# Hybrid trunk layer: gated convolution, window pooling, merged projections, RMS norm

A Trainium2 kernel in Tile, and a series of changes to it. Each change is traced through the code, then its result is given.

The kernel works on transposed activations and splits the fp32 operands of `gemm` into a high and a low `F32R` part, so that `gemm` accumulates three matmuls per contraction block in PSUM. The projections named in `BLOCKS` run as plain products, and the pairs named in `ORDER` run as seven half-size products each in `seven`. Vector work for the pooling windows and the convolution taps waits in `todo`; `fill` issues it as the modelled tensor time `clock["pe"]` advances, and `defer` holds stores back until a later `step`. On-chip tiles rotate through the tags `slot`, `z`, `ws`, `wop`, `bank2` and the small `st` tags, while intermediates pass through DRAM tiles. Tile places the semaphores, and `tc.manual_schedule` lists all five engines, so each one keeps the order of the code.

## The inputs

The reference program's inputs, by name, type and shape:

~~~text
x_prompt: float32 [1, 1024, 1024]
x_sample: float32 [8, 8, 1024]
state_conv: float32 [1, 8, 30, 1024]
state_pool: float32 [1, 8, 15, 1024]
meta_tokens: float32 [16, 1024]
norm_g: float32 [1, 1024]
w_in: float32 [1, 1024, 7168]
conv_w: float32 [1, 31, 1024]
conv_b: float32 [1, 1024]
ln_g: float32 [1, 1024]
ln_b: float32 [1, 1024]
w_conv_out: float32 [1, 1024, 1024]
w_pool_mix: float32 [1, 4, 256, 256]
pool_scale: float32 [1, 1024]
w_pool_out: float32 [1, 1024, 1024]
w_out: float32 [1, 1024, 1024]
final_g: float32 [1024]
~~~

## The kernel

This version passes the check below.

~~~python
from collections import deque
from contextlib import ExitStack
import concourse.bass as bass
import concourse.tile as tile
from concourse import mybir
from concourse._compat import with_exitstack
F32 = mybir.dt.float32
F32R = mybir.dt.float32r
AF = mybir.ActivationFunctionType
ALU = mybir.AluOpType
AX = mybir.AxisListType
P = 128
D = 1024
NK = D // P
NQ = NK // 2
META = 16
SEQ = 1024
TP = META + SEQ
DB, DS = 8, 8
TS = DB * DS
TALL = TP + TS
N1 = TALL // 3
T2 = TALL - META
CW = 31
CB = CW - 1
PB = 15
HM, HP, HS = META // 2, SEQ // 2, TS // 2
HT = HM + HP + HS
H2 = HP + HS
UNITS1 = ((0, HT // 2), (HT // 2, HT))
UNITS2 = ((HM, HM + H2 // 2), (HM + H2 // 2, HT))
UNITS3 = ((0, H2 // 2), (H2 // 2, H2))
ES = CB + DS
PS = PB + DS
WINDOWS = (2, 4, 8, 16)
RMS_EPS = 1e-6
LN_EPS = 1e-5
NSLOT, NWS, NOP, NZ = 34, 10, 6, 11
WARM = 8
NX = 6
BLOCKS = "g0 v0 p6 p7 g1 v1"
ORDER = "g1 v1 g2 v2 g3 v3 q0 q1 q2 q3 b0 b1 b2 b3 a0 a1 a2 a3 s0 s1 s2 s3"
LEAD_LOAD, LEAD_SUM, LEAD_SPLIT = 8, 5, 4
T_PRODUCT = 3.0
ON_DVE = ("q4",)
def t_op(n):
    return 0.22 + n / 960
VG, GG, SG, PG, PSG, GAG, GBG = (8 * i for i in range(7))
OFF_NG, OFF_CB, OFF_LG, OFF_LB, OFF_PS, OFF_CW = 0, 8, 16, 24, 32, 40
NPAR = 40 + NK * CW
@with_exitstack
def hybrid_trunk_kernel(
    ctx: ExitStack,
    tc: tile.TileContext,
    xT: bass.AP,
    xres: bass.AP,
    sconv: bass.AP,
    spool: bass.AP,
    par: bass.AP,
    fg: bass.AP,
    idn: bass.AP,
    w_in: bass.AP,
    w_co: bass.AP,
    w_mix: bass.AP,
    w_po: bass.AP,
    w_out: bass.AP,
    y_prompt: bass.AP,
    y_sample: bass.AP,
    o_cp: bass.AP,
    o_pp: bass.AP,
    o_cs: bass.AP,
    o_ps: bass.AP,
):
    nc = tc.nc
    act, dve, pe, pool, sp = nc.scalar, nc.vector, nc.tensor, nc.gpsimd, nc.sync
    const = ctx.enter_context(tc.tile_pool(name="const", bufs=1))
    wp = ctx.enter_context(tc.tile_pool(name="wp", bufs=1))
    sl = ctx.enter_context(tc.tile_pool(name="sl", bufs=NSLOT))
    sm = ctx.enter_context(tc.tile_pool(name="sm", bufs=2))
    dram = ctx.enter_context(tc.tile_pool(name="dram", bufs=1, space=bass.MemoryType.DRAM))
    ps2 = ctx.enter_context(tc.tile_pool(name="ps2", bufs=4, space=bass.MemoryType.PSUM))
    def slot(name, shape=(T2,), dt=F32):
        return sl.tile([P, *shape], dt, tag="slot", name=name, bufs=NSLOT)
    def bank2(name):
        return ps2.tile([P, 2, 512], F32, tag="bank2", name=name, bufs=4)
    ctx.enter_context(tc.manual_schedule(engines={e.engine for e in (act, dve, pe, pool, sp)}))
    pv = const.tile([P, NPAR], F32, name="pv")
    ones32 = slot("ones32", (P,))
    ones = const.tile([P, P], F32R, name="ones")
    pool.memset(ones32, 1.0 / D)
    pool.tensor_copy(ones, ones32)
    def col(off, i):
        return pv[:, off + i : off + i + 1]
    def split(dst_h, dst_l, src):
        act.copy(dst_h, src)
        dve.tensor_tensor(dst_l, src, dst_h.bitcast(F32), ALU.subtract)
    def split_dma(dst_h, dst_l, src):
        act.copy(dst_h, src)
        act.mul(dst_l, dst_h.bitcast(F32), -1.0)
        pool.dma_start(out=dst_l, in_=src, accum_op=ALU.add)
    def half_raw(name):
        return wp.tile([P, NQ, P], F32, tag="ws", name=name, bufs=NWS)
    def op_tile(name, shape):
        return wp.tile([P, *shape], F32R, tag="wop", name=name, bufs=NOP)
    def half(name, n=HT, dt=F32):
        return wp.tile([P, n], dt, tag="z", name=name, bufs=NZ, padded_shape=[P, HT])
    def half2(name, n):
        return half(name, n).rearrange("p (a b) -> p a b", a=2)
    def v3(ap, n):
        return ap.rearrange("p (a b) -> p a b", b=n)
    def gemm(out, w, xs, units, ks, first, last):
        for k in ks:
            for i, (a, b) in enumerate(((0, 0), (0, 1), (1, 0))):
                for u, (lo, hi) in enumerate(units):
                    pe.matmul(
                        out[:, u, : hi - lo],
                        w(k, a),
                        xs(k, b)[:, lo:hi],
                        start=first and k == ks[0] and i == 0,
                        stop=last and k == ks[-1] and i == 2,
                        skip_group_check=True,
                    )
    due = []
    clock = {"pe": 0.0, "dve": 0.0, "step": 0}
    def defer(steps, run):
        due.append((clock["step"] + steps, run))
    def step(us):
        clock["step"] += 1
        clock["pe"] += us
        for x in [x for x in due if x[0] <= clock["step"]]:
            due.remove(x)
            x[1]()
    def refine(r, a, t):
        dve.tensor_tensor(t, r, r, ALU.mult)
        dve.scalar_tensor_tensor(t, t, -0.5, a, ALU.mult, ALU.mult)
        dve.scalar_tensor_tensor(r, t, 1.5, r, ALU.add, ALU.mult)
    def totals(s, n, name):
        return total_products(total_parts(s, n, name), n, name)
    def total_parts(s, n, name):
        hl = [slot(f"sum{x}_{name}", (2, n), F32R) for x in "hl"]
        split(hl[0], hl[1], s)
        return hl
    def total_products(hl, n, name):
        out = slot(f"total_{name}", (2, n))
        for half in range(2):
            ps = bank2(f"pt{half}_{name}")
            for u in range(2):
                c = slice(u * n // 2, (u + 1) * n // 2)
                for i in range(2):
                    pe.matmul(ps[:, u, : n // 2], ones, hl[i][:, half, c], start=(i == 0), stop=(i == 1))
            act.copy(v3(out[:, half], n // 2), ps[:, :, : n // 2])
        return out
    def inv_root(a, n, eps, name):
        r, t = slot(f"ir_{name}", (2, n)), slot(f"it_{name}", (2, n))
        dve.tensor_scalar(t, a, eps, None, ALU.add)
        act.activation(r, t, AF.Ln)
        act.activation(r, r, AF.Exp, scale=-0.5)
        act.activation(t, r, AF.Square)
        dve.scalar_tensor_tensor(t, a, eps, t, ALU.add, ALU.mult)
        dve.tensor_scalar(t, t, -0.5, 1.5, ALU.mult, ALU.add)
        dve.tensor_tensor(r, r, t, ALU.mult)
        return r
    xs = [slot(f"x{k}", (2, HT)) for k in range(NK)]
    xg = [[slot(f"xg{h}{k}", (2, HT), F32R) for k in range(NK)] for h in range(2)]
    def scale_x(k, h, c):
        src = xs[k][:, h, c]
        hi, lo = xg[h][k][:, 0, c], xg[h][k][:, 1, c]
        act.mul(hi, src, col(OFF_NG, k))
        dve.scalar_tensor_tensor(lo, src, col(OFF_NG, k), hi.bitcast(F32), ALU.mult, ALU.subtract)
    warm = bank2("warm")
    for _ in range(WARM):
        pe.matmul(warm[:, 0, :P], ones32, ones32, start=True, stop=True)
    NF = 4
    d_raw = dram.tile([NK, P, 2, HT], F32, name="d_raw")
    w_raw = [[half_raw(f"raw_p{i}{b}") for b in range(2)] for i in range(NX)]
    ws = []
    for i in range(NX):
        ws.append([op_tile(f"w{s}_p{i}", (NK, P)) if i < 3 else slot(f"w{s}_p{i}", (NK, P), F32R) for s in "hl"])
    full = slice(0, HT)
    x_cuts = {0: [slice(*u) for u in UNITS1]}
    cuts = ((0, 1), (1, NQ), (NQ, NK))
    def raw_part(i, lo, hi):
        return w_raw[i][lo // NQ][:, lo % NQ : (hi - 1) % NQ + 1]
    def load_first(i, lo, hi):
        sp.dma_start(out=raw_part(i, lo, hi), in_=w_in[PG + i][:, lo:hi])
    def split_first(i, lo, hi):
        split(ws[i][0][:, lo:hi], ws[i][1][:, lo:hi], raw_part(i, lo, hi))
    def load_x(k, h, c):
        sp.dma_start(out=xs[k][:, h, c], in_=xT[k, :, h * HT + c.start : h * HT + c.stop])
    for lo, hi in cuts:
        load_first(0, lo, hi)
        if lo == 0:
            sp.dma_start(out=pv, in_=par)
        for c in x_cuts.get(lo, [full]):
            load_x(lo, 0, c)
        for i in range(1, NF):
            load_first(i, lo, hi)
        for k in range(lo + 1, hi):
            load_x(k, 0, full)
    for i in range(NF, NX):
        for lo in (0, NQ):
            load_first(i, lo, lo + NQ)
    for k in range(NK):
        load_x(k, 1, full)
    def keep_raw(j, h, ps):
        z = half(f"rawp{j}{h}")
        act.copy(v3(z, HT // 2), ps[:, :, : HT // 2])
        act.dma_start(out=d_raw[j][:, h], in_=z)
    def plain(out, w, h, ks):
        gemm(
            out,
            lambda k, s: w[s][:, k],
            lambda k, s: xg[h][k][:, s],
            UNITS1,
            ks,
            ks[0] == 0,
            ks[-1] == NK - 1,
        )
    every = tuple(range(NK))
    outs = [bank2(f"pp{i}0") for i in range(NF)]
    for lo, hi in cuts:
        for i in range(NF):
            split_first(i, lo, hi)
            if i == 0:
                for c in x_cuts.get(lo, [full]):
                    scale_x(lo, 0, c)
        for k in range(lo + 1, hi):
            scale_x(k, 0, full)
        for k in range(lo, hi):
            for i in range(NF):
                plain(outs[i], ws[i], 0, (k,))
    xsum = slot("xsum", (2, HT))
    for i in range(NF, NX):
        for lo in (0, NQ):
            split_first(i, lo, lo + NQ)
    for k in range(NK):
        scale_x(k, 1, full)
    def squares(ks):
        for k in ks:
            if k == 0:
                act.activation(xsum, xs[0], AF.Square)
            else:
                sq = slot(f"xsq{k}", (2, HT))
                act.activation(sq, xs[k], AF.Square)
                dve.tensor_tensor(xsum, xsum, sq, ALU.add)
    squares((0, 1))
    for i in range(NF):
        keep_raw(i, 0, outs[i])
    for i in range(NF, NX):
        ps = bank2(f"pp{i}0")
        plain(ps, ws[i], 0, every)
        outs.append(ps)
    squares((2, 3, 4, 5, 6, 7))
    for i in range(NF, NX):
        keep_raw(i, 0, outs[i])
    def plain1(i):
        outs[i] = bank2(f"pp{i}1")
        plain(outs[i], ws[i], 1, every)
    plain1(0)
    xtot = totals(xsum, HT, "x")
    rms = inv_root(xtot, HT, RMS_EPS, "x")
    keep_raw(0, 1, outs[0])
    hx = [[], []]
    def split_x(h, ks, how):
        for k in ks:
            t = slot(f"hx{h}{k}", (2, HT), F32R)
            how(t[:, 0], t[:, 1], xs[k][:, h])
            hx[h].append(t)
    def norm_x(ks):
        for k in ks:
            dve.scalar_tensor_tensor(xs[k], xs[k], col(OFF_NG, k), rms, ALU.mult, ALU.mult)
            split_x(0, (k,), split)
    plain1(1)
    keep_raw(1, 1, outs[1])
    plain1(2)
    norm_x((0,))
    keep_raw(2, 1, outs[2])
    norm_x((1, 2, 3))
    plain1(3)
    keep_raw(3, 1, outs[3])
    norm_x((4, 5, 6))
    plain1(4)
    keep_raw(4, 1, outs[4])
    norm_x((7,))
    split_x(1, (0, 1), split)
    plain1(5)
    keep_raw(5, 1, outs[5])
    split_x(1, (2, 3, 4, 5, 6, 7), split)
    todo = deque()
    def spend(n, count=1):
        clock["dve"] += count * t_op(n)
    def push(group, soon=False):
        todo.insert(1 if soon and todo else len(todo), deque(group))
    def fill(until=None):
        while todo and (until is None or clock["dve"] < until):
            if not todo[0]:
                todo.popleft()
                continue
            cost, run = todo[0].popleft()
            clock["dve"] += cost
            run()
    class Block:
        def __init__(self, src, name):
            self.name, self.src = name, src
        def load(self):
            self.raw = [half_raw(f"raw{b}_{self.name}") for b in range(2)]
            for b in range(2):
                sp.dma_start(out=self.raw[b], in_=self.src[:, b * NQ : (b + 1) * NQ])
        def split(self, how=split_dma):
            self.op = []
            for b in range(2):
                o = op_tile(f"w{b}_{self.name}", (2, NQ, P))
                how(o[:, 0], o[:, 1], self.raw[b])
                self.op.append(o)
        def __call__(self, k, s):
            return self.op[k // NQ][:, s, k % NQ]
    class Weights:
        def __init__(self, src, name):
            self.name = name
            a, b, c, d = (x[:, i * NQ : (i + 1) * NQ] for x in src for i in range(2))
            self.src = {"a": ("a", a), "q3": ("c", c), "q2": ("d", d), "b": ("b", b)}
            self.raw, self.op = {}, {}
        def load(self, what):
            if what in self.src:
                key, src = self.src[what]
                self.raw[key] = half_raw(f"{key}_{self.name}")
                sp.dma_start(out=self.raw[key], in_=src)
        def sum(self, what):
            sums = {"q3": (("q3", "a", "c"),), "q2": (("q1", "c", "d"), ("q2", "q1", "a")), "q4": (("q4", "q2", "b"),)}
            for key, x, y in sums.get(what, ()):
                self.raw[key] = half_raw(f"{key}_{self.name}")
                dve.tensor_tensor(self.raw[key], self.raw[x], self.raw[y], ALU.add)
                spend(512)
        def split(self, what):
            o = op_tile(f"wo{what}_{self.name}", (2, NQ, P))
            if what in ON_DVE:
                split(o[:, 0], o[:, 1], self.raw[what])
                spend(512)
            else:
                split_dma(o[:, 0], o[:, 1], self.raw[what])
            self.op[what] = o
    queue = []
    def prepare(t):
        for lead, f in (
            (LEAD_LOAD, Weights.load),
            (LEAD_SUM, Weights.sum),
            (LEAD_SPLIT, Weights.split),
        ):
            if 0 <= t + lead < len(queue):
                w, what = queue[t + lead]
                f(w, what)
    def product(out, w, t, units, first, last):
        prepare(clock["t"])
        gemm(out, lambda k, s: w[:, s, k], lambda k, s: t[k][:, s], units, tuple(range(NQ)), first, last)
        clock["t"] += 1
        step(T_PRODUCT)
    def seven(w, units, put):
        n = units[0][1] - units[0][0]
        name = w.name
        def product_of(out, what, t, first, last):
            product(out, w.op.pop(what), t_ops[t], units, first, last)
        def keep(what):
            z = half2(f"{what}_{name}", 2 * n)
            act.copy(z, x[:, :, :n])
            return z
        x = bank2(f"px_{name}")
        product_of(x, "a", "11", True, False)
        yield
        v = bank2(f"pv_{name}")
        product_of(v, "q3", "T3", True, False)
        yield
        y = bank2(f"py_{name}")
        act.copy(y[:, :, :n], x[:, :, :n])
        fill(clock["pe"])
        product_of(x, "q2", "T2", False, False)
        c2 = keep("c2")
        fill(clock["pe"])
        product_of(y, "b", "21", False, True)
        put(0, 0, y[:, :, :n])
        fill(clock["pe"])
        product_of(x, "q1", "T1", False, False)
        c4 = keep("c4")
        fill(clock["pe"])
        yield
        fill(clock["pe"] - t_op(2 * n))
        dve.scalar_tensor_tensor(c4, v[:, :, :n], -1.0, c4, ALU.mult, ALU.subtract)
        spend(2 * n)
        product_of(x, "q4", "22", False, True)
        put(0, 1, x[:, :, :n])
        yield
        fill(clock["pe"])
        product_of(v, "d", "T4", False, True)
        put(1, 1, c4)
        yield
        dve.scalar_tensor_tensor(c2, v[:, :, :n], -1.0, c2, ALU.mult, ALU.subtract)
        spend(2 * n)
        put(1, 0, c2)
        fill(clock["pe"])
    d_pool, d_q, d_sga, d_sgb, d_sa, d_c, d_tb = (
        dram.tile([NK, P, 2, H2], F32, name=f"d_{x}") for x in ("pool", "q", "sga", "sgb", "sa", "c", "tb")
    )
    st = ctx.enter_context(tc.tile_pool(name="st", bufs=2))
    def parts(z):
        return z[:, :HM], z[:, HM : HM + HP], z[:, HM + HP :]
    def parts4(z):
        return z[:, :HM], z[:, HM : HM + HP], v3(z[:, HM + HP :], DS)
    lraw = {}
    def pool_load(j):
        if j < NK:
            lraw[j] = [half(f"lraw{j}{h}") for h in range(2)]
            for h in range(2):
                sp.dma_start(out=lraw[j][h], in_=d_raw[j][:, h])
            lraw[j].append(st.tile([P, DB, PB], F32, tag="pst", name=f"pst{j}", bufs=3))
            sp.dma_start(out=lraw[j][2], in_=spool[j])
    def pool_work(j):
        w = WINDOWS[j // 2]
        cur = []
        def start():
            e = slot(f"pe{j}", (TP,))
            es = st.tile([P, DB, PS], F32, tag="pes", name=f"pes{j}", bufs=2)
            cur.extend((e, es, e, es))
            stage = lraw[j][2]
            for h in range(2):
                dst = (
                    e[:, h * HM : (h + 1) * HM],
                    e[:, META + h * HP : META + (h + 1) * HP],
                    es[:, h * DB // 2 : (h + 1) * DB // 2, PB:],
                )
                for o, r, f in zip(dst, parts4(lraw[j][h]), parts4(rms[:, h])):
                    if j < NX:
                        dve.tensor_tensor(o, r, f, ALU.mult)
                    else:
                        dve.tensor_copy(o, r)
            pool.tensor_copy(es[:, :, :PB], stage)
            pool.tensor_copy(stage, es[:, :, DS:])
            defer(2, lambda: sp.dma_start(out=o_pp[j], in_=e[:, TP - PB : TP]))
            defer(1, lambda: sp.dma_start(out=o_ps[j], in_=stage))
        def window(d):
            lo = 2 * d - 1
            s, ss = cur[2:]
            cur[2] = slot(f"pw{j}_{d}", (TP,))
            cur[3] = st.tile([P, DB, PS], F32, tag="pws", name=f"pws{j}_{d}")
            dve.tensor_tensor(cur[2][:, lo:], s[:, lo:], s[:, lo - d : TP - d], ALU.add)
            dve.tensor_tensor(cur[3][:, :, lo:], ss[:, :, lo:], ss[:, :, lo - d : PS - d], ALU.add)
        def last():
            e, es, s, ss = cur
            o = slot(f"pool{j}", (2, H2))
            dve.scalar_tensor_tensor(
                o[:, :, :HP], v3(s[:, META:], HP), 1.0 / w, v3(e[:, META:], HP), ALU.mult, ALU.subtract
            )
            for h in range(2):
                c = slice(h * DB // 2, (h + 1) * DB // 2)
                dve.scalar_tensor_tensor(
                    v3(o[:, h, HP:], DS), ss[:, c, PB:], 1.0 / w, es[:, c, PB:], ALU.mult, ALU.subtract
                )
            defer(1, lambda: sp.dma_start(out=d_pool[j], in_=o))
        work = [(0.0, lambda: pool_load(j + 1)), (2 * (t_op(HP) + 0.5), start)]
        d = 1
        while d < w:
            work.append((t_op(TP) + t_op(DB * PS), lambda d=d: window(d)))
            d *= 2
        work.append((t_op(SEQ) + t_op(TS), last))
        return work
    def flat(z):
        return z.rearrange("p a b -> p (a b)")
    def gate_pair(i, base, name, func, dst, keep=None, n=H2):
        def put(b, h, z):
            o = z
            if not b:
                o = half2(f"z{name}{i}{b}{h}", n)
            act.activation(o, z, func)
            if keep is None:
                act.dma_start(out=dst[2 * i + b][:, h], in_=flat(o))
            else:
                keep[2 * i + b, h] = flat(o)
        return [(w_in[base + 2 * i], w_in[base + 2 * i + 1], f"{name}{i}", UNITS2 if n == H2 else UNITS1, put)]
    glu_gate, pool_gate = {}, {}
    def value_pair(i):
        def put(b, h, z):
            glu(2 * i + b, h, glu_gate.pop((2 * i + b, h)), z)
            if (b, h) in ((0, 1), (1, 0)):
                Conv(2 * i + b)
        return [(w_in[VG + 2 * i], w_in[VG + 2 * i + 1], f"v{i}", UNITS1, put)]
    csum = []
    d_e = dram.tile([NK, P, CB + TP], F32, name="d_e")
    d_es = dram.tile([NK, P, DB, DS], F32, name="d_es")
    zeros = const.tile([P, CB], F32, name="zeros")
    pool.memset(zeros, 0.0)
    for i in range(NK):
        sp.dma_start(out=d_e[i][:, :CB], in_=zeros)
    class Conv:
        fetched, keep = [], False
        def __init__(self, i):
            self.i = i
            work = [(t_op(SEQ) if k else 0.75, lambda k=k: self.taps(k)) for k in range(CW)]
            work.insert(20, (0.0, self.join))
            work.insert(0, (0.0, self.sample_load))
            work += [(1.5, lambda b=b: self.sample(b)) for b in range(0, DB, 2)]
            push(work + [(0.0, self.store)])
            chunks.append(self)
            Conv.more()
        @staticmethod
        def more():
            for x in chunks:
                if len(Conv.fetched) < 2 and not hasattr(x, "e"):
                    Conv.fetched.append(x)
                    x.fetch()
        def fetch(self):
            i = self.i
            e = self.e = slot(f"ce{i}", (CB + TP,))
            sp.dma_start(out=e, in_=d_e[i])
            defer(3, lambda: sp.dma_start(out=o_cp[i], in_=e[:, TP : TP + CB]))
        def sample_load(self):
            i = self.i
            self.state = st.tile([P, DB, CB], F32, tag="cst", name=f"cst{i}", bufs=1)
            self.new = st.tile([P, DB, DS], F32, tag="csn", name=f"csn{i}", bufs=1)
            sp.dma_start(out=self.state, in_=sconv[i])
            sp.dma_start(out=self.new, in_=d_es[i])
        def join(self):
            i, state = self.i, self.state
            es = self.es = st.tile([P, DB, ES], F32, tag="ces", name=f"ces{i}", bufs=1)
            pool.tensor_copy(es[:, :, :CB], state)
            pool.tensor_copy(es[:, :, CB:], self.new)
            pool.tensor_copy(state, es[:, :, DS:])
            defer(1, lambda: sp.dma_start(out=o_cs[i], in_=state))
        def taps(self, k):
            i = self.i
            wk = col(OFF_CW, i * CW + k)
            s = v3(self.e[:, META + k : TP + k], HP)
            if k == 0:
                self.c = slot(f"c{i}", (2, H2))
            c = self.c[:, :, :HP]
            if k == 0:
                dve.tensor_scalar(c, s, wk, col(OFF_CB, i), ALU.mult, ALU.add)
            else:
                dve.scalar_tensor_tensor(c, s, wk, c, ALU.mult, ALU.add)
        def sample(self, b):
            i = self.i
            wk = pv[:, OFF_CW + i * CW : OFF_CW + (i + 1) * CW].unsqueeze(1).to_broadcast([P, DS, CW])
            tap = half(f"tap{i}{b}", 2 * DS * CW).rearrange("p (b t k) -> p b t k", b=2, t=DS)
            for b2 in range(2):
                src = self.es[:, b + b2, : DS + CW - 1]
                win = bass.AP(src.tensor, src.offset, [src.ap[0], [1, DS], [1, CW]])
                dve.tensor_tensor(tap[:, b2], win, wk, ALU.mult)
            cs = self.c[:, :, HP:]
            o = cs[:, b // 4, b % 4 * DS : (b % 4 + 2) * DS]
            dve.tensor_reduce(o, tap.rearrange("p b t k -> p (b t) k"), AX.X, ALU.add)
            if b == DB - 2:
                dve.tensor_scalar(cs, cs, col(OFF_CB, i), None, ALU.add)
        def store(self):
            Conv.fetched.remove(self)
            Conv.more()
            self.stored = not Conv.keep
            if self.stored:
                defer(2, self.put)
        def put(self):
            c = self.__dict__.pop("c")
            sp.dma_start(out=d_c[self.i], in_=c)
            if not csum:
                csum.append(dram.tile([P, 2, H2], F32, name="d_csum"))
                sp.dma_start(out=csum[0], in_=c)
            else:
                pool.dma_start(out=csum[0], in_=c, accum_op=ALU.add)
    chunks = []
    def glu(i, h, z, ps):
        dve.tensor_tensor(v3(z, HT // 2), ps, v3(z, HT // 2), ALU.mult)
        spend(HT)
        m, p, s = parts4(z)
        def out():
            lo = CB + META + h * HP
            sp.dma_start(out=d_e[i][:, lo : lo + HP], in_=p)
            sp.dma_start(out=d_e[i][:, CB + h * HM : CB + (h + 1) * HM], in_=m)
            sp.dma_start(out=d_es[i][:, h * DB // 2 : (h + 1) * DB // 2], in_=s)
        defer(1, out)
    sg = {}
    def put_block(kind, i, h, ps):
        if kind == "p":
            z = half(f"zp{i}{h}")
            act.copy(v3(z, HT // 2), ps)
            act.dma_start(out=d_raw[i][:, h], in_=z)
        elif kind == "g":
            sg[h] = half(f"zg{i}{h}")
            act.activation(v3(sg[h], HT // 2), ps, AF.Sigmoid)
        else:
            glu(i, h, sg.pop(h), ps)
    base = {"p": PG, "g": GG, "v": VG}
    blocks = [(b[0], int(b[1])) for b in BLOCKS.split()]
    ops = [Block(w_in[base[kind] + i], f"{kind}{i}") for kind, i in blocks]
    ops[0].load()
    ops[1].load()
    ops[0].split(split)
    t_ops = {"11": hx[0][:NQ], "21": hx[0][NQ:], "22": hx[1][NQ:]}
    def make_t(k, how):
        xa, xb = xs[k], xs[NQ + k]
        s3, s1, s2, s4 = (half(f"ts{i}{k}") for i in (3, 1, 2, 4))
        dve.tensor_tensor(s3, xb[:, 1], xa[:, 1], ALU.subtract)
        dve.tensor_tensor(s1, xa[:, 0], xa[:, 1], ALU.subtract)
        dve.scalar_tensor_tensor(s2, s1, -1.0, xb[:, 1], ALU.mult, ALU.subtract)
        dve.scalar_tensor_tensor(s4, s2, -1.0, xb[:, 0], ALU.mult, ALU.subtract)
        spend(HT, 4)
        for name, src in (("T3", s3), ("T2", s2), ("T1", s1), ("T4", s4)):
            t = slot(f"t{name}{k}", (2, HT), F32R)
            t_ops.setdefault(name, []).append(t)
            how(t[:, 0], t[:, 1], src)
    steps = {
        "g": lambda i: gate_pair(i, GG, "g", AF.Sigmoid, None, glu_gate, HT),
        "v": value_pair,
        "q": lambda i: gate_pair(i, PSG, "q", AF.Silu, None, pool_gate),
        "b": lambda i: gate_pair(i, GBG, "b", AF.Sigmoid, d_sgb),
        "a": lambda i: gate_pair(i, GAG, "a", AF.Sigmoid, d_sga),
        "s": lambda i: gate_pair(i, SG, "s", AF.Silu, d_sa),
    }
    pairs = []
    for name in ORDER.split():
        for r1, r2, name, units, put in steps[name[0]](int(name[1])):
            w = Weights((r1, r2), name)
            pairs.append((w, seven(w, units, put)))
    queue.append((pairs[0][0], "a"))
    for n, (w, _) in enumerate(pairs):
        queue += [(w, x) for x in ("q3", "q2", "b", "q1")]
        if n + 1 < len(pairs):
            queue.append((pairs[n + 1][0], "a"))
        queue += [(w, x) for x in ("q4", "d")]
    def of_half(t):
        return v3(t, H2 // 2)
    def fetch_half(src, h, name):
        t = half(f"{name}{h}", H2)
        sp.dma_start(out=t, in_=src[:, h])
        return t
    def gemm_half(name, w, xs, h, nk):
        ps = bank2(f"{name}{h}")
        gemm(ps, w, lambda k, s: xs[k][h][:, s], UNITS3, tuple(range(nk)), True, True)
        return ps[:, :, : H2 // 2]
    def operand(name, src, how):
        o = slot(name, (2, H2), F32R)
        how(o[:, 0], o[:, 1], src)
        return o
    class Mix:
        def __init__(self, g):
            self.g = g
            self.raw, self.x = {}, {}
        def load(self, h):
            for k in range(2):
                self.raw[k, h] = fetch_half(d_pool[2 * self.g + k], h, f"lp{2 * self.g + k}")
        def load_w(self):
            g = self.g
            self.wraw = half_raw(f"mraw{g}")
            sp.dma_start(out=self.wraw.rearrange("p k c -> p (k c)"), in_=w_mix[g].rearrange("p k c -> p (k c)"))
        def split_w(self):
            self.w = op_tile(f"m{self.g}", (2, 2, 2 * P))
            split(self.w[:, 0], self.w[:, 1], self.wraw.rearrange("p (k a) c -> p k (a c)", k=2))
            spend(512)
            del self.wraw
        def split(self, h):
            for k in range(2):
                self.x[k, h] = operand(f"px{2 * self.g + k}{h}", self.raw.pop((k, h)), split)
                spend(H2)
        def part(self, h, i):
            j = 2 * self.g + i
            ps = gemm_half(
                f"pmix{j}",
                lambda k, s: self.w[:, s, k, i * P : (i + 1) * P],
                [{h: self.x[k, h]} for k in range(2)],
                h,
                2,
            )
            step(1.5)
            return j, h, ps
        def gate(self, j, h, ps):
            z = pool_gate.pop((j, h))
            dve.scalar_tensor_tensor(of_half(z), ps, col(OFF_PS, j), of_half(z), ALU.mult, ALU.mult)
            spend(H2)
            defer(1, lambda: sp.dma_start(out=d_q[j][:, h], in_=z))
    po = [Block(w_po[d], f"po{d}") for d in range(NK)]
    co = [Block(w_co[d], f"co{d}") for d in range(NK)]
    pool_load(0)
    for j in range(NX):
        push(pool_work(j))
    for n, (kind, i) in enumerate(blocks):
        left = len(blocks) - n
        if n + 2 < len(blocks):
            ops[n + 2].load()
        if n + 1 < len(blocks):
            ops[n + 1].split(split)
            spend(512, 2)
        if left in (3, 2):
            make_t(3 - left, split_dma)
        if left == 1:
            for t in range(-LEAD_LOAD, -LEAD_SPLIT):
                prepare(t)
        for h in (0, 1) if left > 1 else (1, 0):
            ps = bank2(f"p{kind}{i}{h}")
            gemm(ps, ops[n], lambda k, s: hx[h][k][:, s], UNITS1, every, True, True)
            put_block(kind, i, h, ps[:, :, : HT // 2])
            step(2 * T_PRODUCT)
            if left == 1:
                for t in (-4, -3) if h else (-2, -1):
                    prepare(t)
                if h:
                    make_t(2, split)
                    make_t(3, split)
            if left > 1:
                fill(clock["pe"])
        if kind == "p":
            push(pool_work(i), soon=False)
        if kind == "v":
            Conv(i)
    clock["t"] = 0
    names = ORDER.split()
    first_q = names.index("q0")
    q, qraw = [], {}
    def load_q(j):
        qraw[j] = [fetch_half(d_q[j], h, f"lq{j}") for h in range(2)]
    def split_q(j):
        q.append([operand(f"q{j}{h}", z, split) for h, z in enumerate(qraw.pop(j))])
        spend(H2, 2)
    cur = pairs[0][1]
    next(cur), next(cur)
    after = iter(())
    mix = None
    for n in range(len(pairs)):
        nxt = pairs[n + 1][1] if n + 1 < len(pairs) else iter(())
        if mix:
            mix.split(0)
            mix.split_w()
            mix.load(1)
        if n + 1 == len(pairs):
            for j, t in enumerate((1, 1, 2, 2, 3, 4, 5, 5)):
                if j > 1:
                    defer(t - 2, lambda j=j: load_q(j)) if t > 2 else load_q(j)
                defer(t, lambda j=j: split_q(j))
            defer(1, po[0].load)
            defer(3, po[1].load)
            defer(5, lambda: po[0].split(split))
        next(after, None)
        next(cur)
        if mix:
            mix.gate(*mix.part(0, 0))
        next(nxt, None)
        if mix:
            mix.gate(*mix.part(0, 1))
            mix.split(1)
        next(cur)
        if mix:
            mix.gate(*mix.part(1, 0))
        if 0 <= n - first_q < 4:
            coming = Mix(n - first_q)
            coming.load(0)
            coming.load_w()
        else:
            coming = None
        if n + 2 == len(pairs):
            load_q(0)
            load_q(1)
        next(cur)
        tail = mix.part(1, 1) if mix else None
        next(nxt, None)
        if tail:
            mix.gate(*tail)
        mix = coming
        after, cur = cur, nxt
    next(after, None)
    Conv.keep = True
    conv, cx, lsa, norm = {}, [], {}, {}
    def load_sa(i):
        if i < NK:
            lsa[i] = [fetch_half(d_sa[i], h, f"lsa{i}") for h in range(2)]
    def load_conv(lo, hi):
        for i in range(lo, hi):
            if getattr(chunks[i], "stored", False):
                conv[i] = slot(f"lc{i}", (2, H2))
                sp.dma_start(out=conv[i], in_=d_c[i])
    def load_sum():
        norm["sum"] = slot("lcsum", (2, H2))
        sp.dma_start(out=norm["sum"], in_=csum[0])
    def sum_rest(i):
        if not chunks[i].stored:
            conv[i] = chunks[i].c
            dve.tensor_tensor(norm["sum"], norm["sum"], conv[i], ALU.add)
    def begin_totals(key, name, work):
        parts_ = total_parts(norm[key], H2, name)
        def run():
            norm[name] = total_products(parts_, H2, name)
            push(work)
        defer(1, run)
    def centre(i):
        if i < NK:
            dve.tensor_tensor(conv[i], conv[i], norm["mean"], ALU.subtract)
            norm[i] = slot("vsum" if i == 0 else f"csq{i}", (2, H2))
            act.activation(norm[i], conv[i], AF.Square)
        if i > 1:
            dve.tensor_tensor(norm[0], norm[0], norm.pop(i - 1), ALU.add)
    def root():
        norm["rstd"] = inv_root(norm["var"], H2, LN_EPS, "c")
        load_sa(0)
        load_sa(1)
    def branch_a(i):
        load_sa(i + 2)
        cx.append([])
        dve.tensor_tensor(conv[i], conv[i], norm["rstd"], ALU.mult)
        act.activation(conv[i], conv[i], AF.Silu, bias=col(OFF_LB, i), scale=col(OFF_LG, i))
        for h in range(2):
            dve.tensor_tensor(conv[i][:, h], conv[i][:, h], lsa[i][h], ALU.mult)
            cx[i].append(operand(f"cx{i}{h}", conv[i][:, h], split))
    finish_a = [(5.0, root)] + [(5.2, lambda i=i: branch_a(i)) for i in range(NK)]
    squares_ = [(2.7, lambda i=i: centre(i)) for i in range(NK + 1)]
    squares_.append((1.3, lambda: begin_totals(0, "var", finish_a)))
    push([(1.3, lambda i=i: sum_rest(i)) for i in range(NK)] + [(1.3, lambda: begin_totals("sum", "mean", squares_))])
    for d in range(NK):
        (po + co)[d + 2].load()
        lb = [fetch_half(d_sgb[d], h, f"lb{d}") for h in range(2)]
        (po + co)[d + 1].split(split)
        spend(512, 2)
        for h in range(2):
            ps = gemm_half(f"ppo{d}", po[d], q, h, NK)
            dve.tensor_tensor(of_half(lb[h]), ps, of_half(lb[h]), ALU.mult)
            spend(H2)
            defer(1, lambda d=d, h=h, z=lb[h]: sp.dma_start(out=d_tb[d][:, h], in_=z))
            step(2 * T_PRODUCT)
            if d == 0:
                load_conv(h * 4, h * 4 + 4)
                if h:
                    load_sum()
            else:
                fill(clock["pe"])
    while todo or due:
        fill()
        step(0.0)
    mx = []
    wo = {}
    ltb, lga = {}, {}
    def load_merge(d):
        ltb[d] = [fetch_half(d_tb[d], h, f"ltb{d}") for h in range(2)]
        lga[d] = [fetch_half(d_sga[d], h, f"lga{d}") for h in range(2)]
    def load_wo(k, tiles):
        wo[k] = []
        for n in range(2):
            raw = half_raw(f"rawo{k}{n}").rearrange("p a b -> p (a b)")
            sp.dma_start(out=raw, in_=w_out[k][:, n * 512 : (n + 1) * 512])
            t = tiles(n)
            split(t[0], t[1], raw)
            wo[k].append(t)
    def wo_op(k):
        def tiles(n):
            o = op_tile(f"wo{k}{n}", (2, 512))
            return o[:, 0], o[:, 1]
        return tiles
    def wo_slot(k):
        def tiles(n):
            o = slot(f"wo{k}{n}", (2, 512), F32R)
            return o[:, 0], o[:, 1]
        return tiles
    def wo_ws(k):
        def tiles(n):
            return [
                wp.tile([P, 512], F32R, tag="ws", name=f"wo{k}{n}{s}", bufs=NWS) for s in "hl"
            ]
        return tiles
    load_merge(0)
    for d in range(NK):
        if d + 1 < NK:
            load_merge(d + 1)
        if d + 2 < NK:
            co[d + 2].load()
        if d + 1 < NK:
            co[d + 1].split(split)
        if d == 6:
            load_wo(0, wo_ws(0))
        if d == 7:
            load_wo(1, wo_op(1))
        mx.append([])
        for h in range(2):
            ps = gemm_half(f"pco{d}", co[d], cx, h, NK)
            ga = lga[d][h]
            dve.tensor_tensor(of_half(ga), ps, of_half(ga), ALU.mult)
            dve.tensor_tensor(ga, ga, ltb[d][h], ALU.add)
            mx[d].append(operand(f"mx{d}{h}", ga, split))
            step(6.0)
            if d == 7 and h == 0:
                for k in range(2, 6):
                    load_wo(k, wo_slot(k))
    for k in range(6, NK):
        load_wo(k, wo_slot(k))
    fgb = slot("fgb", (D,))
    sp.dma_start(out=fgb, in_=fg.to_broadcast([P, D]))
    def finish(xr, halves_, dst, name):
        s4 = sm.tile([P, 5], F32, tag="s4", name=f"s4_{name}")
        rows = xr.shape[0]
        r, t, a0, a1, a = (s4[:rows, x : x + 1] for x in range(5))
        sq = slot(f"sq{name}", (D,))
        for ns, add in halves_:
            add()
            c = slice(ns[0] * 512, ns[-1] * 512 + 512)
            act.activation(sq[:rows, c], xr[:, c], AF.Square, accum_out=a1 if ns[0] else a0)
            if ns[0] == 0:
                dve.tensor_scalar(a, a0, 1.0 / D, RMS_EPS, ALU.mult, ALU.add)
            else:
                dve.scalar_tensor_tensor(a, a1, 1.0 / D, a, ALU.mult, ALU.add)
            dve.tensor_tensor(xr[:, c], xr[:, c], fgb[:rows, c], ALU.mult)
        act.activation(r, a, AF.Sqrt)
        dve.reciprocal(r, r)
        refine(r, a, t)
        for ns, _ in halves_:
            c = slice(ns[0] * 512, ns[-1] * 512 + 512)
            dve.tensor_scalar(xr[:, c], xr[:, c], r, None, ALU.mult)
            sp.dma_start(out=dst[:, c], in_=xr[:, c])
    def project(ps, passes, ns):
        for k in range(NK):
            for s, (x, w) in enumerate(passes):
                for n in ns:
                    pe.matmul(
                        ps[:, n - ns[0]],
                        x(k),
                        wo[k][n][w],
                        start=(k == 0 and s == 0),
                        stop=(k == NK - 1 and s == len(passes) - 1),
                    )
    def prompt_tile(i, parts_):
        lo = i % 4 * P
        xr = slot(f"xr{i}", (D,))
        sp.dma_start(out=xr, in_=xres[i * P : i * P + P])
        h, l = (lambda k, s=s: mx[k][i // 4][:, s, lo : lo + P] for s in range(2))
        def part(ns):
            def add():
                ps = bank2(f"pwo{i}_{ns[0]}")
                project(ps, ((h, 0), (h, 1), (l, 0)), ns)
                c = slice(ns[0] * 512, ns[-1] * 512 + 512)
                dve.tensor_tensor(v3(xr[:, c], 512), ps[:, : len(ns)], v3(xr[:, c], 512), ALU.add)
            return ns, add
        finish(xr, [part(ns) for ns in parts_], y_prompt[i * P : (i + 1) * P], f"{i}")
    both = slot("both", (D,), F32R)
    for k in range(NK):
        for s in range(2):
            o = both[:, k * P + s * TS : k * P + (s + 1) * TS]
            for h in range(2):
                act.copy(o[:, h * HS : (h + 1) * HS], mx[k][h][:, s, HP:].bitcast(F32))
    def sample_tile():
        xr = slot("xrs", (D,))
        sp.dma_start(out=xr[:TS], in_=xres[SEQ:])
        low = slot("low", (D,))
        hl = lambda k: both[:, k * P : (k + 1) * P]
        def add():
            ps = bank2("pwos")
            project(ps, ((hl, 0), (hl, 1)), range(2))
            act.copy(v3(low[:TS], 512), ps[TS:])
            dve.tensor_tensor(v3(xr[:TS], 512), ps[:TS], v3(xr[:TS], 512), ALU.add)
            dve.tensor_tensor(xr[:TS], xr[:TS], low[:TS], ALU.add)
        finish(xr[:TS], [(range(2), add)], y_sample, "s")
    for i in range(8):
        if i == 4:
            sample_tile()
        prompt_tile(i, (range(2),) if i < 7 else ((0,), (1,)))
_INS = ["xT", "xres", "sconv", "spool", "par", "fg", "idn", "w_in", "w_co", "w_mix", "w_po", "w_out"]
_OUTS = [(SEQ, D), (TS, D), (NK, P, CB), (NK, P, PB), (NK, P, DB, CB), (NK, P, DB, PB)]
def kernel(**inputs):
    import numpy as np
    import concourse.bacc as bacc
    from concourse.bass_utils import run_bass_kernel_spmd
    g = {k: np.asarray(v) for k, v in inputs.items()}
    def blocks(w):
        return np.ascontiguousarray(w.reshape(NK, P, -1, P).transpose(2, 1, 0, 3))
    def cols(v):
        return v.reshape(NK, P).T
    toks = np.concatenate([g["x_prompt"][0], g["x_sample"].reshape(TS, D)], axis=0)
    samp = g["x_sample"].reshape(TS, D)
    x_all = np.concatenate(
        [
            part[h * n : (h + 1) * n]
            for h in range(2)
            for part, n in ((g["meta_tokens"], HM), (g["x_prompt"][0], HP), (samp, HS))
        ],
        axis=0,
    )
    data = {
        "xT": np.ascontiguousarray(x_all.T).reshape(NK, P, TALL),
        "xres": np.ascontiguousarray(toks),
        "sconv": np.ascontiguousarray(g["state_conv"][0].reshape(DB, CB, NK, P).transpose(2, 3, 0, 1)),
        "spool": np.ascontiguousarray(g["state_pool"][0].reshape(DB, PB, NK, P).transpose(2, 3, 0, 1)),
        "par": np.ascontiguousarray(
            np.concatenate(
                [
                    cols(g["norm_g"][0]),
                    cols(g["conv_b"][0]),
                    cols(g["ln_g"][0]),
                    cols(g["ln_b"][0]),
                    cols(g["pool_scale"][0]),
                    g["conv_w"][0].reshape(CW, NK, P).transpose(2, 1, 0).reshape(P, NK * CW),
                ],
                axis=1,
            )
        ),
        "fg": np.ascontiguousarray(g["final_g"].reshape(1, D)),
        "idn": np.eye(P, dtype=np.float32),
        "w_in": blocks(g["w_in"][0]),
        "w_co": blocks(g["w_conv_out"][0]),
        "w_mix": np.ascontiguousarray(g["w_pool_mix"][0].reshape(4, 2, P, 2 * P).transpose(0, 2, 1, 3)),
        "w_po": blocks(g["w_pool_out"][0]),
        "w_out": np.ascontiguousarray(g["w_out"][0]).reshape(NK, P, D),
    }
    nc = bacc.Bacc("TRN2", target_bir_lowering=False, num_devices=1, dynamic_dma_scratch_size=1024)
    arrays, args = {}, []
    for name in _INS:
        a = data[name]
        arrays[f"in_{name}"] = a
        args.append(nc.dram_tensor(f"in_{name}", a.shape, mybir.dt.from_np(a.dtype), kind="ExternalInput").ap())
    for i, shape in enumerate(_OUTS):
        args.append(nc.dram_tensor(f"out_{i}", shape, F32, kind="ExternalOutput").ap())
    with tile.TileContext(nc) as tc:
        hybrid_trunk_kernel(tc, *args)
    r = run_bass_kernel_spmd(nc, [arrays], core_ids=[0]).results[0]
    o = [np.asarray(r[f"out_{i}"]) for i in range(len(_OUTS))]
    return (
        o[0].reshape(1, SEQ, D),
        o[1].reshape(DB, DS, D),
        np.ascontiguousarray(o[2].transpose(2, 0, 1)).reshape(1, 1, CB, D),
        np.ascontiguousarray(o[3].transpose(2, 0, 1)).reshape(1, 1, PB, D),
        np.ascontiguousarray(o[4].transpose(2, 3, 0, 1)).reshape(1, DB, CB, D),
        np.ascontiguousarray(o[5].transpose(2, 3, 0, 1)).reshape(1, DB, PB, D),
    )
~~~

## The check

Each version is built for the chip and then run in the instruction-level simulator with its race detector on. The run must end, and the outputs must be finite and agree with the reference within bounds. A version can fail by a data race (a PSUM bank conflict among them), a semaphore race, a deadlock, NaN or inf, wrong values, a read of memory that it has not written, or a refusal by the build. The simulator fills memory that was never written with NaN and refuses most reads of bytes that still belong to an earlier tile. Tile gives a tile its slot at its first write; tiles of one tag take their slots in the order in which the code first writes them, while other ready work may be reordered; a deadlock over slots is found when the kernel is built.

## Change 1, to the kernel above

~~~diff
--- before.py
+++ after.py
@@ -38,8 +38,8 @@
 NSLOT, NWS, NOP, NZ = 34, 10, 6, 11
 WARM = 8
 NX = 6
-BLOCKS = "g0 v0 p6 p7 g1 v1"
-ORDER = "g1 v1 g2 v2 g3 v3 q0 q1 q2 q3 b0 b1 b2 b3 a0 a1 a2 a3 s0 s1 s2 s3"
+BLOCKS = "g0 v0 p6 p7 " + " ".join(f"g{i} v{i}" for i in range(1, 8))
+ORDER = "q0 q1 q2 q3 b0 b1 b2 b3 a0 a1 a2 a3 s0 s1 s2 s3"
 LEAD_LOAD, LEAD_SUM, LEAD_SPLIT = 8, 5, 4
 T_PRODUCT = 3.0
 ON_DVE = ("q4",)
@@ -85,7 +85,7 @@
         return ps2.tile([P, 2, 512], F32, tag="bank2", name=name, bufs=4)
     ctx.enter_context(tc.manual_schedule(engines={e.engine for e in (act, dve, pe, pool, sp)}))
     pv = const.tile([P, NPAR], F32, name="pv")
-    ones32 = slot("ones32", (P,))
+    ones32 = const.tile([P, P], F32, name="ones32")
     ones = const.tile([P, P], F32R, name="ones")
     pool.memset(ones32, 1.0 / D)
     pool.tensor_copy(ones, ones32)
~~~

The change runs all sixteen g and v projections as plain blocks through `BLOCKS`, starts `ORDER` at `q0`, and moves `ones32` from the `slot` tag to the `const` pool. Two things are to be checked: whether all pools together fit in an SBUF partition with `ones32` in `const`, and whether `d_pool[0]` and `d_pool[1]` are written before the first `Mix` loads them.

Per partition, `const` holds `pv` 1,152 bytes, `ones` 512, `zeros` 128 after padding and now `ones32` 512: 2,304. `wp` holds 10 × 2,048, 6 × 4,096 and 11 × 2,208: 69,344. `sl` holds 34 × 4,416, its largest tile being `(2, HT)`: 150,144. `sm` holds 64. `st` needs 3 × 480 for `pst`, 4 × 736 for `pes` and `pws`, and 960 + 256 + 1,216: 6,816.

The Trainium skill's SBUF page gives 224 KiB less the DMA descriptor scratch, here `dynamic_dma_scratch_size=1024`: 228,352 bytes. The pools sum to 228,672. `st` is opened last and finds at most 6,496 bytes for its 6,816, so it cannot be placed.

`pool_work(0)` costs 5.795 and starts at 1.507, so the first `fill`, with limit 6, runs it through `last`. Its `d_pool[0]` store is queued at step 2, and that of `d_pool[1]` at step 3. The first `Mix` loads after all 36 block steps, from the same DRAM tile, so this place holds. The allocation of `st` stops the build.

Verdict: the build refuses it.

Result: the version was refused by the build.

~~~text
ValueError: Not enough space for pool "st" with 6.65625 kb per partition, max_allocated=0 in MemoryType.SB. There was 6.1875 kb per partition left
  Pool allocated at kernel.py:402
  line 1009, in kernel: hybrid_trunk_kernel(tc, *args)
~~~

## Change 2, to the kernel above

This one passes the check and is taken as given; some later changes start from it.

~~~diff
--- before.py
+++ after.py
@@ -38,8 +38,8 @@
 NSLOT, NWS, NOP, NZ = 34, 10, 6, 11
 WARM = 8
 NX = 6
-BLOCKS = "g0 v0 p6 p7 g1 v1"
-ORDER = "g1 v1 g2 v2 g3 v3 q0 q1 q2 q3 b0 b1 b2 b3 a0 a1 a2 a3 s0 s1 s2 s3"
+BLOCKS = "g0 v0 p6 p7 " + " ".join(f"g{i} v{i}" for i in range(1, 8))
+ORDER = "q0 q1 q2 q3 b0 b1 b2 b3 a0 a1 a2 a3 s0 s1 s2 s3"
 LEAD_LOAD, LEAD_SUM, LEAD_SPLIT = 8, 5, 4
 T_PRODUCT = 3.0
 ON_DVE = ("q4",)
@@ -85,7 +85,7 @@
         return ps2.tile([P, 2, 512], F32, tag="bank2", name=name, bufs=4)
     ctx.enter_context(tc.manual_schedule(engines={e.engine for e in (act, dve, pe, pool, sp)}))
     pv = const.tile([P, NPAR], F32, name="pv")
-    ones32 = slot("ones32", (P,))
+    ones32 = const.tile([P, P], F32, name="ones32")
     ones = const.tile([P, P], F32R, name="ones")
     pool.memset(ones32, 1.0 / D)
     pool.tensor_copy(ones, ones32)
@@ -410,7 +410,7 @@
             lraw[j] = [half(f"lraw{j}{h}") for h in range(2)]
             for h in range(2):
                 sp.dma_start(out=lraw[j][h], in_=d_raw[j][:, h])
-            lraw[j].append(st.tile([P, DB, PB], F32, tag="pst", name=f"pst{j}", bufs=3))
+            lraw[j].append(st.tile([P, DB, PB], F32, tag="pst", name=f"pst{j}", bufs=2))
             sp.dma_start(out=lraw[j][2], in_=spool[j])
     def pool_work(j):
         w = WINDOWS[j // 2]
~~~

## Change 3, to the kernel above

~~~diff
--- before.py
+++ after.py
@@ -806,23 +806,30 @@
     squares_ = [(2.7, lambda i=i: centre(i)) for i in range(NK + 1)]
     squares_.append((1.3, lambda: begin_totals(0, "var", finish_a)))
     push([(1.3, lambda i=i: sum_rest(i)) for i in range(NK)] + [(1.3, lambda: begin_totals("sum", "mean", squares_))])
+    lb = {}
+    def load_lb(d):
+        if d < NK:
+            lb[d] = [fetch_half(d_sgb[d], h, f"lb{d}") for h in range(2)]
+    load_lb(0)
     for d in range(NK):
         (po + co)[d + 2].load()
-        lb = [fetch_half(d_sgb[d], h, f"lb{d}") for h in range(2)]
-        (po + co)[d + 1].split(split)
-        spend(512, 2)
+        load_lb(d + 1)
+        (po + co)[d + 1].split(split_dma)
         for h in range(2):
             ps = gemm_half(f"ppo{d}", po[d], q, h, NK)
-            dve.tensor_tensor(of_half(lb[h]), ps, of_half(lb[h]), ALU.mult)
+            step(2 * T_PRODUCT)
+            if d < 2:
+                load_conv(d * 4 + h * 2, d * 4 + h * 2 + 2)
+            if d == 2 and h == 0:
+                load_sum()
+            if d == 7 and h == 0:
+                co[1].split(split_dma)
+            if d > 0:
+                fill(clock["pe"])
+            z = lb[d][h]
+            dve.tensor_tensor(of_half(z), ps, of_half(z), ALU.mult)
             spend(H2)
-            defer(1, lambda d=d, h=h, z=lb[h]: sp.dma_start(out=d_tb[d][:, h], in_=z))
-            step(2 * T_PRODUCT)
-            if d == 0:
-                load_conv(h * 4, h * 4 + 4)
-                if h:
-                    load_sum()
-            else:
-                fill(clock["pe"])
+            defer(1, lambda d=d, h=h, z=z: sp.dma_start(out=d_tb[d][:, h], in_=z))
     while todo or due:
         fill()
         step(0.0)
@@ -862,15 +869,23 @@
             load_merge(d + 1)
         if d + 2 < NK:
             co[d + 2].load()
-        if d + 1 < NK:
+        if 0 < d < NK - 1:
             co[d + 1].split(split)
         if d == 6:
             load_wo(0, wo_ws(0))
         if d == 7:
             load_wo(1, wo_op(1))
         mx.append([])
+        if d == 0:
+            early = {(d, h): bank2(f"pco{d}{h}") for d in range(2) for h in range(2)}
+            for k in range(NK):
+                for (d_, h), ps in early.items():
+                    gemm(ps, co[d_], lambda k, s: cx[k][h][:, s], UNITS3, (k,), k == 0, k == NK - 1)
         for h in range(2):
-            ps = gemm_half(f"pco{d}", co[d], cx, h, NK)
+            if d < 2:
+                ps = early[d, h][:, :, : H2 // 2]
+            else:
+                ps = gemm_half(f"pco{d}", co[d], cx, h, NK)
             ga = lga[d][h]
             dve.tensor_tensor(of_half(ga), ps, of_half(ga), ALU.mult)
             dve.tensor_tensor(ga, ga, ltb[d][h], ALU.add)
~~~

The change prefetches `lb`, spreads `load_conv` and `load_sum` over later steps, uses `split_dma`, moves `fill` before the gating, and interleaves the first four `pco` products. Two things are to be checked: whether `norm["sum"]` is set before `fill` runs anything that uses it, and whether the `z` buffers suffice for `lb` and `lsa` given the order of loads and `d_tb` stores on `sp`.

The `sum_rest` items are pushed behind all eight `Conv` groups. `load_sum()` follows the `step` that brings `clock["pe"]` to 588: 72 for blocks, 462 for 154 products, 24 for mix parts and five times 6. The loop's earlier fills have limits 576 and 582. `clock["dve"]` adds up every charge: 362.8 for the `Conv` groups, 66.9 for pool work and 191.3 of `spend` in blocks and pairs. It has passed 621 when the last `Conv` item is done, and `fill` starts an item only below its limit. So `norm["sum"]` is set before any use.

The `z` tag has 11 buffers. At `load_lb(d + 1)` two are written, `lb[d]` holds two and `lb[d - 1][1]` awaits its store; a `tap` makes six. `root`, the first to load `lsa`, needs 37.3 more charged, beyond 658, while the loop's last limit is 654. It therefore runs under `while todo or due:`, where `step(0.0)` queues the last `d_tb` store before `finish_a` is pushed. `lsa` then holds at most six, so every load finds its buffer released by earlier code.

Verdict: it passes the check.

Result: the version passed the check.

## Change 4, on top of change 2

~~~diff
--- before.py
+++ after.py
@@ -35,7 +35,7 @@
 WINDOWS = (2, 4, 8, 16)
 RMS_EPS = 1e-6
 LN_EPS = 1e-5
-NSLOT, NWS, NOP, NZ = 34, 10, 6, 11
+NSLOT, NWS, NOP, NZ = 35, 10, 6, 11
 WARM = 8
 NX = 6
 BLOCKS = "g0 v0 p6 p7 " + " ".join(f"g{i} v{i}" for i in range(1, 8))
~~~

The change raises `NSLOT` from 34 to 35, so the `slot` tag has one more buffer. Two things are to be checked: whether the `sl` pool still fits in an SBUF partition beside `const`, `wp`, `sm` and `st`, and whether every `slot` tile's buffer, under the new count, is released by instructions that do not wait on that tile's own first write.

The largest `slot` tile is `(2, HT)`, 1,104 floats or 4,416 bytes, so 35 buffers make `sl` 154,560 bytes per partition. `const` takes 2,304 with `ones32`, `wp` 69,344 (10 × 2,048, 6 × 4,096, 11 × 2,208) and `sm` 64. Together they take 226,272. A partition has 224 KiB less `dynamic_dma_scratch_size=1024`, that is 228,352 bytes, so at most 2,080 remain.

`st` is opened after the others and needs 2 × 480 for `pst`, 2 × 736 for `pes`, 2 × 736 for `pws`, and 960, 256 and 1,216 for `cst`, `csn` and `ces`: 6,336. It does not fit, and the total of 232,608 exceeds the partition by 4,256.

`NSLOT` occurs only as the buffer count of `sl` and of its tag. No instruction moves, and the `slot` tiles are first written in the same order as in the version it starts from. One more buffer only takes waits away, so it adds no circle of releases. The build stops at `st`, for want of space.

Verdict: the build refuses it.

Result: the version was refused by the build.

~~~text
ValueError: Not enough space for pool "st" with 6.1875 kb per partition, max_allocated=0 in MemoryType.SB. There was 1.875 kb per partition left
  Pool allocated at kernel.py:402
  line 1009, in kernel: hybrid_trunk_kernel(tc, *args)
~~~

## Change 5, on top of change 2

~~~diff
--- before.py
+++ after.py
@@ -85,7 +85,7 @@
         return ps2.tile([P, 2, 512], F32, tag="bank2", name=name, bufs=4)
     ctx.enter_context(tc.manual_schedule(engines={e.engine for e in (act, dve, pe, pool, sp)}))
     pv = const.tile([P, NPAR], F32, name="pv")
-    ones32 = const.tile([P, P], F32, name="ones32")
+    ones32 = slot("ones32", (P,))
     ones = const.tile([P, P], F32R, name="ones")
     pool.memset(ones32, 1.0 / D)
     pool.tensor_copy(ones, ones32)
@@ -434,7 +434,7 @@
             pool.tensor_copy(es[:, :, :PB], stage)
             pool.tensor_copy(stage, es[:, :, DS:])
             defer(2, lambda: sp.dma_start(out=o_pp[j], in_=e[:, TP - PB : TP]))
-            defer(1, lambda: sp.dma_start(out=o_ps[j], in_=stage))
+            defer(2, lambda: sp.dma_start(out=o_ps[j], in_=stage))
         def window(d):
             lo = 2 * d - 1
             s, ss = cur[2:]
~~~

The change returns `ones32` from `const` to the `slot` tag and defers each `o_ps` store by two steps instead of one. Two things are to be checked: whether the buffer of `ones32` is released after the `warm` matmuls without blocking later `slot` tiles, and whether each `o_ps` store is queued on `sp` before the `pool_load` that needs its `pst` buffer.

`ones32` is the first `slot` tile. `pool.memset(ones32, 1.0 / D)` writes it; `pool.tensor_copy(ones, ones32)` and the eight `warm` matmuls read it. All stand ahead of the code's other `slot` writes and wait for none of them, so its buffer returns freely.

`pool_load(0)` fills `pst0` before the blocks. The `fill` after step 1 starts at 1.507 with limit 6 and runs `pool_load(1)`, `start` to 4.013, `window(1)` to 5.728 and `last` to 7.302. Both `pst` buffers are now held, and `start` has set the `o_ps[0]` store for step 3. Step 2 raises the limit to 12, and its `fill` begins with `pool_load(2)`, whose third DMA on `sp` needs a buffer for `pst2`.

`pst0` is released only by the `o_ps[0]` store, queued on `sp` at step 3, behind that load. `pst1` is first read by the `start` of pool 1, which is also traced after that load. `sp` keeps code order, and the Trainium skill's DMA page puts a DMA's wait on the issuing sequencer. The load waits for the store, and the store waits behind the load: deadlock.

Verdict: it deadlocks.

Result: the version deadlocked.

~~~text
DeadlockException: Deadlock detected!
Tile pst2_1149 (needed by I-1150, InstDMACopy from kernel.py::414) is waiting for a slot of tag 'pst' of pool 'st' (bufs=2); all of that tag's slots are held by pst0_1006, pst1_1073.
If the tiles on a line above must be live at the same time, raise bufs= for their tag or give some of them another tag.
  line 1008, in kernel: with tile.TileContext(nc) as tc:
~~~

## Change 6, to the kernel above

~~~diff
--- before.py
+++ after.py
@@ -35,11 +35,11 @@
 WINDOWS = (2, 4, 8, 16)
 RMS_EPS = 1e-6
 LN_EPS = 1e-5
-NSLOT, NWS, NOP, NZ = 34, 10, 6, 11
+NSLOT, NWS, NOP, NZ = 35, 10, 6, 11
 WARM = 8
 NX = 6
-BLOCKS = "g0 v0 p6 p7 g1 v1"
-ORDER = "g1 v1 g2 v2 g3 v3 q0 q1 q2 q3 b0 b1 b2 b3 a0 a1 a2 a3 s0 s1 s2 s3"
+BLOCKS = "g0 v0 p6 p7 " + " ".join(f"g{i} v{i}" for i in range(1, 8))
+ORDER = "q0 q1 q2 q3 b0 b1 b2 b3 a0 a1 a2 a3 s0 s1 s2 s3"
 LEAD_LOAD, LEAD_SUM, LEAD_SPLIT = 8, 5, 4
 T_PRODUCT = 3.0
 ON_DVE = ("q4",)
~~~

The change raises `NSLOT` from 34 to 35, lists all g and v projections in `BLOCKS`, and starts `ORDER` at `q0`. Two things are to be checked: whether the `slot` tiles of the longer block phase obtain buffers without a circular wait, and whether the `sl` pool with 35 buffers fits in an SBUF partition beside the other pools.

When the blocks start, 8 `xs`, 16 `hx` and `rms` are live: 25. `pool_work` adds at most five: its `pe`, two window tiles, and the previous `pe` and `pool` awaiting deferred stores. `Conv` adds at most four: two `ce`, a `c` in use and a `c` awaiting `put`. That is 34 of 35. Later `rms` and the pool tiles are gone, and `make_t` reads `xs[k]` and `xs[NQ + k]` for the last time before it writes its four `slot` tiles, and the last reads of `hx[1][:NQ]` precede `make_t(2, split)`, so these tiles reach 28, plus the four of `Conv`. Every release lies earlier in the code, so no circle forms.

In bytes per partition, `sl` takes 35 × 4,416 = 154,560, `const` 1,792, `wp` 69,344 (10 × 2,048, 6 × 4,096, 11 × 2,208) and `sm` 64: 225,760. Of 224 KiB less `dynamic_dma_scratch_size=1024`, 228,352, at most 2,592 remain. `st`, opened last, needs 3 × 480 + 4 × 736 + 960 + 256 + 1,216 = 6,816. It cannot be placed, and the build refuses the kernel there.

Verdict: the build refuses it.

Result: the version was refused by the build.

~~~text
ValueError: Not enough space for pool "st" with 6.65625 kb per partition, max_allocated=0 in MemoryType.SB. There was 2.375 kb per partition left
  Pool allocated at kernel.py:402
  line 1009, in kernel: hybrid_trunk_kernel(tc, *args)
~~~
